# A change to a kernel

A Trainium2 kernel in raw Bass. Each change is traced through the code before it is run; then its result is given, and at the end why.

## The inputs

From the reference program:

~~~python
D_MODEL = 2048
BATCH = 1
SEQ = 256
DEPTH = 1
MEM_LEN = 256
EPS = 1e-6
NEG_INF = -1e30
ROPE_THETA = 500000.0
Q_BLOCK = 128
DA_HEADS = 8
DA_DK = 64
DA_DV = 2 * DA_DK
NSA_HEADS = 16
NSA_GROUPS = 4
NSA_HPG = NSA_HEADS // NSA_GROUPS
NSA_DK = 64
CMP_LEN = 32
CMP_STRIDE = 16
CMP_HIDDEN = 128
SEL_LEN = 64
SEL_TOPK = 16
WINDOW = 512
FORCE_BONUS = 100.0
ROPE_DIM = DA_DK // 4
X_HEADS = 4
X_DH = 128
PEER_HEADS = 8
PEER_NKEYS = 128
PEER_EXPERTS = PEER_NKEYS * PEER_NKEYS
PEER_DQ = 256
PEER_TOPK = 16
PEER_CHUNK = 128
SPLIT_SIZES = (DA_HEADS * 2 * DA_DK, DA_HEADS * 2 * DA_DK, DA_HEADS * DA_DV,
               NSA_HEADS * NSA_DK, 6 * NSA_GROUPS * NSA_DK, NSA_HEADS * 3, 2 * D_MODEL)
IN_COLS = sum(SPLIT_SIZES)
SPLIT_POINTS = [int(o) for o in np.cumsum(SPLIT_SIZES)[:-1]]
kernel_name = 'hybrid_diffattn_nsa_peer_block'
~~~

The reference program's inputs, by name, type and shape:

~~~text
x: float32 [1, 256, 2048]
mem: float32 [1, 256, 2048]
positions: int32 [1, 256]
norm_mix_g: float32 [1, 2048]
w_in: float32 [1, 2048, 9776]
da_lambda_q1: float32 [1, 64]
da_lambda_k1: float32 [1, 64]
da_lambda_q2: float32 [1, 64]
da_lambda_k2: float32 [1, 64]
da_subln_g: float32 [1, 128]
nsa_cmp_pos: float32 [1, 32, 64]
nsa_cmpk_w1: float32 [1, 2048, 128]
nsa_cmpk_w2: float32 [1, 128, 64]
nsa_cmpv_w1: float32 [1, 2048, 128]
nsa_cmpv_w2: float32 [1, 128, 64]
w_branch_da: float32 [1, 1024, 2048]
w_branch_nsa: float32 [1, 1024, 2048]
w_out: float32 [1, 2048, 2048]
norm_x_g: float32 [1, 2048]
norm_mem_g: float32 [1, 2048]
w_xq: float32 [1, 2048, 512]
w_xkv: float32 [1, 2048, 1024]
w_xo: float32 [1, 512, 2048]
norm_ffn_g: float32 [1, 2048]
peer_wq: float32 [1, 2048, 2048]
peer_keys1: float32 [1, 128, 128]
peer_keys2: float32 [1, 128, 128]
peer_u: float32 [1, 16384, 2048]
peer_v: float32 [1, 16384, 2048]
norm_final_g: float32 [2048]
~~~

## The kernel

This version passes the check below. Parts that the changes do not touch are left out, as marked.

~~~python
import math
from contextlib import ExitStack
import numpy as np
import concourse.bass as bass
from concourse import mybir
F32 = mybir.dt.float32
U32 = mybir.dt.uint32
I32 = mybir.dt.int32
F32R = mybir.dt.float32r
ALU = mybir.AluOpType
ACT = mybir.ActivationFunctionType
AX = mybir.AxisListType
P = 128
D = 2048
S = 256
C = S // P
KT = D // P
NW = 512
PIECES = 8
KS = KT // PIECES
# ... lines 21 to 29 left out
NG_COLS = N_H * 3
# ... lines 31 to 38 left out
X_H, X_DH = 4, 128
X_SCALE = X_DH ** -0.5
PH, PK, NKEYS = 8, 16, 128
UNITS = PH * C
HW = 2 * NKEYS
HK = KS * NW // HW
HP = PIECES // 2
T_KV, T_QKV, T_NG, T_BG, T_BR, T_WO, T_XQ, T_XO, T_PQ = 0, 2, 13, 14, 22, 26, 30, 31, 32
N_TILES = 36
N_QKV, N_BG, N_BR, N_WO, N_PQ = 11, 8, 4, 4, 4
A_PQ = T_XO
H_MEM, H_X, H_OT, H_MIX, H_X2, H_OX, H_X3 = 0, 8, 16, 24, 32, 40, 42
# ... lines 51 to 59 stand in the diff
LAG = 2
# ... lines 61 to 66 stand in the diff
def raw_slot(g):
    if g < 2 * HP:
        return 11 + g
    return g if g < 11 else (g - 11) % 8
# ... lines 71 to 84 left out
        self.eng, self.sem, self.n, self.var, self.per = eng, sem, 0, None, 0
# ... lines 86 to 95 left out
def block_program(nc, x, mem, positions, norm_mix_g, w_in, lq1, lk1, lq2, lk2, subln_g, cmp_pos, ck1, ck2,
# ... lines 97 to 99 left out
    with ctx:
        def sb(name, shape, dt=F32):
            return ctx.enter_context(nc.sbuf_tensor(name, shape, dt))
        def sem(name):
            return ctx.enter_context(nc.semaphore(name))
# ... lines 105 to 127 left out
        xn3 = xn3_t[:, :, :]
# ... lines 129 to 143 left out
        later = big[:, 4 * D:4 * D + 6144]
        xf = big[:, 7 * D:9 * D].rearrange("p (k s) -> p k s", k=KT)
# ... lines 146 to 156 left out
        kT = arena[:, 1024:1280]
        Sc, Pr, at = ([m[:, f:f + 1024].rearrange("p (b n) -> p b n", b=2) for m in (arena, later)] for f in (1536, 2560, 3584))
        dqk = arena[:, 4608:5120].rearrange("p (c t n) -> p c t n", c=C, t=2)
# ... lines 160 to 165 stand in the diff
        raw_pieces = [wq[:, s, :, :] for s in range(8)] + [later[:, f:f + KS * NW].rearrange("p (k n) -> p k n", k=KS) for f in (2048, 3072, 5120)] + [wb[:, s, :, :] for s in range(8)]
        scores = later[:, 0:UNITS * 256]
        qpT = later[:, 4096:5120].rearrange("p (j s) -> p j s", j=4)
        half_mix = big[:, 2048:2560]
        vmem = sb("vmem", [P, C, NW])
        kxT = sb("kxT", [P, X_H, S])
# ... lines 172 to 198 left out
        sums = sb("sums", [P, 6, 4])
        rec = sb("rec", [P, 8])
# ... lines 201 to 209 left out
        kxT_flat = kxT[:, :, :].rearrange("p h s -> p (h s)")
        wk = vmem_flat[:, 0:256].rearrange("p (t n) -> p t n", t=2)
        wk2 = vmem_flat[:, 256:512]
        top = sb("top", [P, 2, PK])
        topi = sb("topi", [P, 2, PK], U32)
        topf = sb("topf", [P, 2, PK])
        cand = vmem_flat[:, 512:768].rearrange("p (a b) -> p a b", a=PK)
        sc16 = sb("sc16", [P, PK])
        ci = sb("ci", [P, PK], U32)
# ... lines 219 to 234 left out
        B = [psum[:, n * NW:(n + 1) * NW] for n in range(8)]
# ... lines 236 to 251 left out
        tp_ready = [sem(f"tp_ready{b}") for b in range(2)]
        tp_free = [sem(f"tp_free{b}") for b in range(2)]
        consts_ready, sq_done, ms_done, rstd_done, xn_done = map(sem, ("consts_ready", "sq_done", "ms_done", "rstd_done", "xn_done"))
        dve_steps, act_steps, pool_steps = map(sem, ("dve_steps", "act_steps", "pool_steps"))
        angle_ready, sin_done, rope_done = map(sem, ("angle_ready", "sin_done", "rope_done"))
        lam_in, lam_exp = sem("lam_in"), sem("lam_exp")
        cmp_staged, blk_ready, hid_ready, hid_done, cmp_ready, cmp_done = map(sem, ("cmp_staged", "blk_ready", "hid_ready", "hid_done", "cmp_ready", "cmp_done"))
        staged, sc_ready, sc_free, nm_ready, exp_done = map(sem, ("staged", "sc_ready", "sc_free", "nm_ready", "exp_done"))
        da_ready, pt_ready, at_ready, pv_ready, ev_done = map(sem, ("da_ready", "pt_ready", "at_ready", "pv_ready", "ev_done"))
        dT_ready, dT_free, nqT_ready, nqT_free, kT_ready, kT_free, cs_ready, cs_free, pcT_ready, pcT_free = map(sem, (
            "dT_ready", "dT_free", "nqT_ready", "nqT_free", "kT_ready", "kT_free", "cs_ready", "cs_free", "pcT_ready", "pcT_free"))
        cm_ready, cexp_done, cp_ready = map(sem, ("cm_ready", "cexp_done", "cp_ready"))
        subln_sq, subln_ms, subln_rstd, subln_done, mix_ready, h_done = map(sem, ("subln_sq", "subln_ms", "subln_rstd", "subln_done", "mix_ready", "h_done"))
        idx_ready, idx_v_ready = map(sem, ("idx_ready", "idx_v_ready"))
        pool_turns, pe_turns, dve_turns = map(sem, ("pool_turns", "pe_turns", "dve_turns"))
        u_landed = [sem(f"u_landed{r}") for r in range(RING)]
        v_landed = [sem(f"v_landed{r}") for r in range(RING)]
        dot_done, v_used, route_scores, route_exp, gelu_done, ga_ready, diag_ready, vacc_free, y_done = map(
# ... lines 270 to 276 stand in the diff
        def last_slot(j):
            return (v_ring, u_ring)[j % 2][:, j % (2 * RING) // 2, :]
        def last_landed(eng, j):
            r, turn = j % (2 * RING) // 2, j // (2 * RING) + 1
# ... lines 281 to 288 left out
        def head_wide(piece):
            return piece.rearrange("p k n -> p (k n)").rearrange("p (k n) -> p k n", k=HK)
# ... lines 291 to 296 left out
        def _(sp):
            def mem_quarter(q):
                cols = slice(q * NW, (q + 1) * NW)
                sp.dma_start(mn[:, :, cols], mem_v[:, :, cols]).then_inc(mem_landed[q], 16)
# ... lines 301 to 350 left out
            def raw_piece(g):
                s = raw_slot(g)
                if g < 2 * HP:
                    src = pq_heads[g % HP][:, :, g // HP * HW:(g // HP + 1) * HW]
                    dst = head_wide(raw_pieces[s])
                else:
                    tile, n = 1 + (g - 2 * HP) // PIECES, g % PIECES
                    src = pq[n][:, :, tile * NW:(tile + 1) * NW]
                    dst = raw_pieces[s]
                sp.dma_start(dst, src).then_inc(wq_landed[s], 16)
            for n in range(PIECES):
                load(n, T_XQ, xq[n])
            sp.wait_ge(w_used, T_XQ * PIECES + WR)
            for g in range(HP):
                raw_piece(g)
            for i in range(WR):
                sp.wait_ge(w_split, T_XQ * PIECES + WR + i + 1 + WR)
                xo_piece(i)
            for i in range(WR, PIECES):
                sp.wait_ge(w_used, T_XQ * PIECES + WR + (i - WR) // 2 + 1 + WR)
                xo_piece(i)
            sp.wait_ge(w_used, T_XO * PIECES + WR)
            sp.dma_start(grow, norm_ffn_g[0].partition_broadcast(P)).then_inc(grow_landed, 16)
            for g in range(HP, 2 * HP):
                raw_piece(g)
# ... lines 376 to 383 stand in the diff
                    sp.wait_ge(xo_done, X_H + (g - 11) // 2 + 1)
                else:
                    sp.wait_ge(wq_used, g - 7)
                raw_piece(g)
            sp.wait_ge(wq_used, RAWS)
            sp.dma_start(gfin[:, :], norm_final_g.partition_broadcast(P)).then_inc(gfin_landed, 16)
            sp.wait_ge(y_done, 1)
            last_landed(sp, PK - 2)
            sp.dma_start(out_v[:, 0, :], xn3[:, 0, :]).then_inc(out_landed, 16)
            for n in range(2):
                for q, ready, count in ((n, y_act, n + 1), (n + 2, y_done, n + 2)):
                    sp.wait_ge(ready, count)
                    sp.dma_start(out_v[:, 1, q * NW:(q + 1) * NW], xn3[:, 1, q * NW:(q + 1) * NW]).then_inc(out_landed, 16)
            sp.wait_ge(out_landed, 16 * 5)
        @block.gpsimd
        def _(pool):
# ... lines 400 to 463 left out
            def fetch_u(u, j, par):
                r = j % RING
                pool.wait_ge(dot_done, u * 16 + (j + 1))
                if not isinstance(u, int):
                    pool.sem_inc(pool_turns, 1)
                nc.gpsimd.indirect_dma_start(u_ring[:, r, :], None, peer_u[0],
                                             bass.IndirectOffsetOnAxis(ap=idx_u[par][:, j:j + 1], axis=0)).then_inc(u_landed[r], 16)
# ... lines 471 to 482 left out
            def fetch_last(j):
# ... lines 484 to 488 left out
                else:
                    pool.wait_ge(v_added, k - RING + 1)
                nc.gpsimd.indirect_dma_start(last_slot(j), None, peer_v[0],
                                             bass.IndirectOffsetOnAxis(ap=idx_v[1][:, j:j + 1], axis=0)
                                             ).then_inc((v_landed, u_landed)[j % 2][k % RING], 16)
            def both_rows(u, par, more=True):
                for j in range(PK):
# ... lines 496 to 501 left out
                    else:
                        if j + U_LEAD == PK:
                            pool.wait_ge(v_used, UNITS * 16 + (RING - 32))
# ... lines 505 to 507 left out
            def step(u, par, more=True):
                pool.wait_ge(v_used, u * 16 + (RING - 32))
                pool.sem_inc(pool_turns, 1)
                keep_indices(u - 1, 1 - par)
                both_rows(u, par, more)
            pool.wait_ge(idx_first, 1)
# ... lines 514 to 539 stand in the diff
                if j % 2 == 0:
                    if ahead == PK:
                        pool.wait_ge(idx_ready, 4)
                    fetch_u(2 + ahead // PK, ahead % PK, ahead // PK)
                    ahead += 1
# ... lines 545 to 557 left out
        def _(pe):
            def tp_begin(n):
                pe.wait_ge(tp_free[n % 2], n // 2 + 1)
                return B[2 + n % 2]
            def evacuated(n):
                pe.wait_ge(tp_free[n % 2], n // 2 + 2)
# ... lines 564 to 568 left out
            def transposes(n, tiles):
                bank = tp_begin(n)
                pe.sem_inc(pe_turns, 1)
                transpose_all(bank, tiles).then_inc(tp_ready[n % 2], 1)
            def part(tile, acc, n, lhs, bank=0, first=0, final=PIECES - 1, cols=NW):
                pe.wait_ge(w_split, tile * PIECES + (n + 1 + WR))
                for c in range(C):
                    if n == first:
                        pe.wait_ge((acc_free if bank == 0 else nacc_free)[c], acc + 1)
                    for k in range(KS):
                        hi, lo = (lhs[:, t, (n - first) * KS + k, c * P:(c + 1) * P] for t in range(2))
                        w_h, w_l = (ws[:, n % WR, t, k, 0:cols] for t in range(2))
                        dst = B[bank + c][:, 0:cols]
# ... lines 582 to 632 left out
            for n in range(PIECES):
# ... lines 634 to 636 left out
                for k in range(KS):
                    kk = n * KS + k
                    w_h, w_l = (ws[:, n % WR, t, k, 0:NG_COLS] for t in range(2))
                    dst = B[0][0:NG_COLS, 0:S]
# ... lines 641 to 684 left out
            with pe.Fori(0, N_G) as g:
                for j in range(2):
                    step = g * 2 + j
                    U = [g * 12 + (6 * j + u) for u in range(6)]
# ... lines 689 to 831 left out
            def qx_transposes(c):
                pe.wait_ge(act_steps, 5 + 2 * c)
# ... lines 834 to 845 left out
            def XS(v):
                c, hp = v // 2, v % 2
                for m in range(2):
                    last = nc.tensor.matmul(B[X_BANKS[v]][:, m * S:(m + 1) * S], qxT[:, 2 * hp + m, c * P:(c + 1) * P],
                                            kxT[:, 2 * hp + m, :], start=True, stop=True)
                last.then_inc(sc_ready, 1)
# ... lines 852 to 880 stand in the diff
                                            start=(k == 0), stop=(k == X_H - 1))
                    if k == X_H - 1:
# ... lines 883 to 893 stand in the diff
                    kk = n * HK + k
                    last = nc.tensor.matmul(B[c][:, 0:HW], xf[:, kk, c * P:(c + 1) * P], head_wide(raw_pieces[raw_slot(n)])[:, k, :],
                                            start=(kk == 0), stop=(kk == KT - 1))
                if c == 1:
                    last.then_inc(wq_used, 1)
                elif n == HP - 1:
                    last.then_inc(acc0_ready, 1)
            def h0_transposes(c):
                pe.wait_ge(act_steps, 8 + c)
                transposes(G_H0T[c], [(stage_b[:, c, t * P:(t + 1) * P], t * P) for t in range(2)])
            def h0_scores(c):
                evacuated(G_H0T[c])
                bank = tp_begin(G_H0S[c])
# ... lines 907 to 924 stand in the diff
            def h1_scores():
                evacuated(G_H1T)
                bank = tp_begin(G_H1S)
                for c in range(C):
                    for half in range(2):
                        last = nc.tensor.matmul(bank[:, (2 * c + half) * P:(2 * c + half + 1) * P],
                                                qpT[:, 2 + half, c * P:(c + 1) * P], keysT[:, half, :],
                                                start=True, stop=True)
                last.then_inc(tp_ready[1], 1)
            def raw_tile_piece(i, n):
                g = 2 * HP + (i - 1) * PIECES + n
                pe.wait_ge(wq_landed[raw_slot(g)], 16 * raw_turn(g))
                if n == 0 and i == 1:
                    pe.wait_ge(act_steps, 9)
                for c in range(C):
                    if n == 0 and i > 1:
                        pe.wait_ge(acc_free[c], i + A_PQ + 1)
                    for k in range(KS):
                        last = nc.tensor.matmul(B[c], xf[:, n * KS + k, c * P:(c + 1) * P], raw_pieces[raw_slot(g)][:, k, :],
                                                start=(n == 0 and k == 0), stop=(n == PIECES - 1 and k == KS - 1))
                    if c == C - 1:
                        last.then_inc(wq_used, 1)
                    elif n == PIECES - 1:
                        last.then_inc(acc0_ready, 1)
# ... lines 949 to 954 left out
            def tile_scores(i):
                for c in range(C):
                    pe.wait_ge(tp_free[c], i * 2 + GQ // 2 + 2)
                for hh in range(2):
# ... lines 959 to 963 left out
                    last.then_inc(tp_ready[hh], 1)
            def v_slot(u, c, j, first=False, final=False):
                r = j % RING
                pe.wait_ge(v_landed[r], u * 64 + 16 * (j // RING + 1))
# ... lines 968 to 976 left out
            pe.wait_ge(sc_free, 48 + LAG)
            for c in range(C):
                pe.wait_ge(nacc_free[c], 1 + N_BR)
# ... lines 980 to 1024 stand in the diff
            for i in range(1, N_PQ):
                for n in range(2 if i == 1 else 0, PIECES):
                    raw_tile_piece(i, n)
# ... lines 1028 to 1038 left out
            for c in range(C):
                pe.wait_ge(acc_free[c], A_PQ + N_PQ + 1)
                pe.wait_ge(tp_free[c], (GQ + 14) // 2 + 2)
# ... lines 1042 to 1054 left out
        def _(act):
            A = nc.scalar.activation
# ... lines 1057 to 1083 left out
            def four(n):
                return B[2 + n % 2].rearrange("p (t s) -> p t s", t=4)
# ... lines 1086 to 1097 left out
            def evac(n, dst, src):
                act.wait_ge(tp_ready[n % 2], n // 2 + 1)
                A(dst, src, ACT.Copy).then_inc(tp_free[n % 2], 1)
# ... lines 1101 to 1172 left out
            def x_exps(v):
                act.wait_ge(nm_ready, 48 + v + 1)
                act.wait_ge(pt_ready, 48 + v + 1)
                for m in range(2):
                    last = A(Pr[1][:, v % 2, m * S:(m + 1) * S], B[X_BANKS[v]][:, m * S:(m + 1) * S], ACT.Exp,
                             scale=X_SCALE, bias=x_nmx[:, v, m:m + 1], accum_out=sums[:, v, 1 + m:2 + m])
                last.then_inc(exp_done, 1)
            def copy_pt(U, u, nt, x=0):
                act.wait_ge(pt_ready, U + 1 + LAG)
                act.wait_ge(pv_ready, U + 1)
                A(at[x][:, u % 2, 0:nt * P], B[6][:, 0:nt * P], ACT.Copy).then_inc(at_ready, 1)
            with act.Fori(0, N_G) as g:
                for j in range(2):
                    step = g * 2 + j
                    U = [g * 12 + (6 * j + u) for u in range(6)]
# ... lines 1188 to 1243 left out
            def x2_hi(i):
                for c in range(C):
                    act.wait_ge(tp_ready[c], i + (G_X2 // 2 + 1))
                    A(xr2[:, 0, bass.ds(i * 4, 4), c * P:(c + 1) * P], four(c), ACT.Copy).then_inc(hi_done, 1)
# ... lines 1248 to 1266 left out
            def x_query(c):
                copy_acc(c, T_XQ, T_XQ, stage_b[:, c, :], 2)
                act.wait_ge(acc_free[c], T_XQ + 2)
                act.sem_inc(act_steps, 2)
# ... lines 1271 to 1279 stand in the diff
                A(stage_b[:, c, :], h[:, c, q * NW:(q + 1) * NW], ACT.Square, accum_out=h_ssq[:, c, q:q + 1]).then_inc(h_sq, 1)
                act.wait_ge(h_sq, 4 * c + q + 1)
            x_query(0)
            x_query_T(0)
            x_exps(0), x_exps(1)
            x_query(1)
# ... lines 1286 to 1302 stand in the diff
                        act.wait_ge(acc0_ready, i + (A_PQ + 1))
                    else:
                        act.wait_ge(wq_used, i * PIECES + 2 * HP)
                    A(stage_b[:, c, :], B[c], ACT.Copy, scale=rstd[:, 6 + c:7 + c]).then_inc(acc_free[c], 1)
                    act.wait_ge(acc_free[c], i + (A_PQ + 2))
                    act.sem_inc(act_steps, 1)
                for c in range(C):
                    act.wait_ge(tp_ready[c], i * 2 + (GQ // 2 + 1))
                    A(qpT[:, :, c * P:(c + 1) * P], four(c), ACT.Copy).then_inc(tp_free[c], 1)
                for hh in range(2):
                    act.wait_ge(tp_ready[hh], i * 2 + (GQ // 2 + 2))
                    A(scores[:, bass.ds(i * 1024 + 512 * hh, 512)] if not isinstance(i, int) else scores[:, i * 1024 + 512 * hh:i * 1024 + 512 * hh + 512],
                      B[2 + hh], ACT.Copy).then_inc(tp_free[hh], 1)
            def route_softmax(u):
                act.wait_ge(route_scores, u + 1)
                A(ex[:, :], sc16[:, :], ACT.Exp, bias=nsc[:, :], accum_out=exs[:, 0:1]).then_inc(route_exp, 1)
            def h0_query(c):
                if c == 0:
                    act.wait_ge(acc0_ready, A_PQ + 1)
                else:
                    act.wait_ge(wq_used, HP)
# ... lines 1324 to 1341 stand in the diff
            for c in range(C):
                act.wait_ge(acc_free[c], A_PQ + 2)
            act.sem_inc(act_steps, 1)
            evac(G_H1T, qpT[:, 2:4, :], B[2].rearrange("p (t s) -> p t s", t=2))
            evac(G_H1S, scores[:, 2 * HW:4 * HW], B[3])
            route_softmax(1)
            query_tile(1)
            def gelu(par, u):
                act.wait_ge(dot_done, u * 16 + (16 + RING))
                A(act_u[:, :], dots[:, par, :], ACT.Gelu, scale=rstd[:, 6 + par:7 + par]).then_inc(gelu_done, 1)
            def diagonals(par, u, js):
                for j in js:
# ... lines 1354 to 1361 stand in the diff
            gelu(1, 1)
            diagonals(0, 0, range(RING, 12))
            route_softmax(3)
# ... lines 1365 to 1379 left out
            def last_diagonals(ps):
                for p in ps:
                    act.wait_ge(v_used, (UNITS - 1) * 16 + (p + 1))
                    A(diag[:, p % RING, :], ident[:, :], ACT.Copy, scale=ga[:, 1, 2 * p:2 * p + 1]).then_inc(diag_ready, 1)
# ... lines 1384 to 1396 left out
        def _(dve):
# ... lines 1398 to 1562 left out
            with dve.Fori(0, N_G) as g:
                link.loop(g, ATT_STEPS)
                for j in range(2):
                    step = g * 2 + j
                    U = [g * 12 + (6 * j + u) for u in range(6)]
# ... lines 1568 to 1704 left out
            def XEV(v):
                c, hp, bank = v // 2, v % 2, B[5 if v == 1 else 7]
                dve.wait_ge(pv_ready, 48 + v + 1 + LAG)
                link(V.reciprocal(rec[:, 2 * v:2 * v + 2], sums[:, v, 1:3]))
                V.tensor_tensor(ox[:, c, 256 * hp:256 * hp + 256].rearrange("p (m d) -> p m d", m=2), bank[:, 0:256].rearrange("p (m d) -> p m d", m=2),
                                rec[:, 2 * v:2 * v + 2].unsqueeze(2).broadcast_to([P, 2, P]), ALU.mult).then_inc(ev_done, 1)
# ... lines 1711 to 1717 stand in the diff
                V.tensor_scalar(x_nmx[:, v, :], x_max[:, v, :], -X_SCALE, None, ALU.mult).then_inc(nm_ready, 1)
            def xo_out(p):
# ... lines 1720 to 1726 stand in the diff
            def mean_h(c):
                dve.wait_ge(h_sq, 4 * c + 3)
                link(V.reduce_sum(h_msq[:, c, 0:1], h_ssq[:, c, 0:3], axis=AX.X))
                link(V.tensor_scalar(h_msq[:, c, 1:2], h_msq[:, c, 0:1], 1.0 / D, EPS, ALU.mult, ALU.add))
                dve.wait_ge(h_sq, 4 * c + 4)
                V.scalar_tensor_tensor(out=msq[:, 6 + c:7 + c], in0=h_ssq[:, c, 3:4], scalar=1.0 / D, in1=h_msq[:, c, 1:2],
                                       op0=ALU.mult, op1=ALU.add).then_inc(ms_done, 1)
            def best8(src, vals, ids):
                dve.sem_inc(dve_turns, 1)
                link(V.max(vals[:, 0:8], src))
                dve.sem_inc(dve_turns, 1)
            def next8(src, scratch, vals, ids):
                link(V.match_replace(scratch, vals[:, 0:8], src, -3.0e38))
                dve.sem_inc(dve_turns, 1)
                link(V.max(vals[:, 8:16], scratch))
                dve.sem_inc(dve_turns, 1)
                link(V.max_index(ids[:, 8:16], vals[:, 8:16], scratch))
            def candidates():
                halves = [(wk[:, t, :], wk2[:, t * P:(t + 1) * P], top[:, t, :], topi[:, t, :]) for t in range(2)]
                dve.sem_inc(dve_turns, 1)
                for src, scratch, vals, ids in halves:
                    last = V.max(vals[:, 0:8], src)
                link(last)
                dve.sem_inc(dve_turns, 1)
                for src, scratch, vals, ids in halves:
                    V.max_index(ids[:, 0:8], vals[:, 0:8], src)
                for src, scratch, vals, ids in halves:
                    last = V.match_replace(scratch, vals[:, 0:8], src, -3.0e38)
                link(last)
                dve.sem_inc(dve_turns, 1)
                for src, scratch, vals, ids in halves:
                    last = V.max(vals[:, 8:16], scratch)
                link(last)
                dve.sem_inc(dve_turns, 1)
                for src, scratch, vals, ids in halves:
                    last = V.max_index(ids[:, 8:16], vals[:, 8:16], scratch)
                link(last)
                V.tensor_copy(topf[:, :, :], topi[:, :, :])
                link(V.tensor_tensor(cand[:, :, :], top[:, 0, :].unsqueeze(2).broadcast_to([P, PK, PK]),
                                     top[:, 1, :].unsqueeze(1).broadcast_to([P, PK, PK]), ALU.add))
            cand_flat = cand[:, :, :].rearrange("p a b -> p (a b)")
            def decode(u, par, cols, ready):
                n = cols.stop - cols.start
                V.tensor_scalar(ab[:, 0, cols], ci[:, cols], 4, None, ALU.logical_shift_right)
                link(V.tensor_scalar(ab[:, 1, cols], ci[:, cols], PK - 1, None, ALU.bitwise_and))
                link(V.tensor_copy(abf[:, :, cols], ab[:, :, cols]))
                for t in range(2):
                    last = V.tensor_tensor(onehot[:, t, cols, :], abf[:, t, cols].unsqueeze(2).broadcast_to([P, n, PK]),
                                           iota16[:, :].unsqueeze(1).broadcast_to([P, n, PK]), ALU.is_equal)
# ... lines 1776 to 1787 left out
                    dve.wait_ge(idx_v_ready, u - 1)
                V.scalar_tensor_tensor(out=idx_u[par][:, cols], in0=e12[:, 0, cols], scalar=float(NKEYS), in1=e12[:, 1, cols],
                                       op0=ALU.mult, op1=ALU.add).then_inc(ready, 1)
            def max_score():
                V.tensor_scalar(nsc[:, :], sc16[:, 0:1], -1.0, None, ALU.mult).then_inc(route_scores, 1)
            def route_keys(src):
                link(V.tensor_copy(wk[:, :, :].rearrange("p t n -> p (t n)"), src))
                candidates()
            def route_pairs(u, par):
                dve.wait_ge(route_exp, u)
                best8(cand_flat, sc16, ci)
                V.max_index(ci[:, 0:8], sc16[:, 0:8], cand_flat)
                next8(cand_flat, wk2[:, :], sc16, ci)
# ... lines 1801 to 1809 stand in the diff
                decode(0, 0, slice(0, 8), idx_first)
            def first_route_rest():
                next8(cand_flat, wk2[:, :], sc16, ci)
                max_score()
                decode(0, 0, slice(8, PK), idx_ready)
            def route_weights(u, par):
                dve.wait_ge(route_exp, u + 1)
                link(V.reciprocal(exs[:, 1:2], exs[:, 0:1]))
                link(V.tensor_scalar(gw[:, par, :], ex[:, :], exs[:, 1:2], None, ALU.mult))
            XMX(0), XMX(1)
# ... lines 1820 to 1836 stand in the diff
                dve.wait_ge(dot_done, u * 16 + (j + RING))
                V.scalar_tensor_tensor(out=product, in0=u_ring[:, r, :], scalar=1.0, in1=xn3[:, par, :], op0=ALU.mult, op1=ALU.mult,
# ... lines 1839 to 1842 left out
                    dve.wait_ge(diag_ready, u * 16 - 16)
                V.tensor_tensor(ga[:, par, :], act_u[:, :], gw[:, par, :], ALU.mult).then_inc(ga_ready, 1)
# ... lines 1845 to 1854 stand in the diff
                if j == 12:
                    route_weights(1, 1)
            def step(u, par, route_next, weigh_last=True):
                for j in range(PK):
                    dot(u, par, j)
                    if route_next and j == 3:
                        route_keys(scores[:, bass.ds(u * 256 + 256, 256)] if not isinstance(u, int) else scores[:, u * 256 + 256:u * 256 + 512])
                    if route_next and j == 5:
# ... lines 1863 to 1869 stand in the diff
            dve.wait_ge(tp_free[1], G_H1S // 2 + 2)
            step(1, 1, True, False)
            step(2, 0, True, False)
            weigh(2, 0)
            for hh in range(2):
                dve.wait_ge(tp_free[hh], (GQ + 14) // 2 + 2)
# ... lines 1876 to 1885 left out
            def add_slot(k):
# ... lines 1887 to 1890 left out
                V.scalar_tensor_tensor(out=h[:, 1, :], in0=last_slot(j), scalar=ga[:, 1, j:j + 1], in1=h[:, 1, :],
                                       op0=ALU.mult, op1=ALU.add).then_inc(v_added, 1)
# ... lines 1893 to 1954 left out
~~~

## The check

Each version is built for the chip and then run in the instruction-level simulator with its race detector on. The run must end, and the outputs must be finite and agree with the reference within bounds. A version can fail by a data race, a semaphore race, a deadlock, NaN or inf, wrong values, a read of memory that it has not written, or a refusal by the build. The simulator fills memory that was never written with NaN and refuses most reads of bytes that still belong to an earlier tile.

## Change 1, to the kernel above

~~~diff
--- before.py
+++ after.py
@@ -51,9 +51,9 @@
 N_MEM, N_X, N_X2, N_X3 = 0, 8, 16, 24
 G_MEM, G_POS, G_KEYS, G_MK, G_X, G_CMP, G_NG, G_ATT = 0, 8, 9, 10, 12, 20, 24, 26
 G_OT = G_ATT
-G_MIX, G_X2, G_QX, G_OX, G_X3 = (G_OT + n for n in (8, 16, 24, 26, 28))
-G_H0T, G_H0S = (G_X3 + 4, G_X3 + 10), (G_X3 + 5, G_X3 + 11)
-G_H1T, G_H1S = G_X3 + 12, G_X3 + 13
+G_MIX, G_X2, G_QX = (G_OT + n for n in (8, 16, 24))
+G_OX, G_X3, G_H0T, G_H0S = ((G_QX + n, G_QX + m) for n, m in ((2, 9), (3, 10), (7, 14), (8, 15)))
+G_H1T, G_H1S = G_QX + 16, G_QX + 17
 GQ = G_H1S + 1 - 4
 T_CMP = T_QKV + K_CMP // NW
 ATT_STEPS, ROUTE_STEPS = 56, 17
@@ -61,6 +61,7 @@
 RING = 4
 S_BANK = (4, 2)
 X_BANKS = (4, 5, 0, 1)
+XO_BANK = (4, 5, 4, 5, 6, 7, 1, 0)
 U_LEAD = 4
 QR = 19
 RAWS = 2 * HP + (N_PQ - 1) * PIECES
@@ -160,6 +161,7 @@
         nqs = arena[:, 5120:5632].rearrange("p (c t k d) -> p c t k d", c=C, t=2, k=2)
         kks = arena[:, 1280:1536].rearrange("p (c k d) -> p c k d", c=C, k=2)
         pcT = arena[0:N_CMP, 5632:6144].rearrange("p (t s) -> p t s", t=2)
+        x_at = [later[:, f:f + 512] for f in (3584, 2048)]
         qxT = later[:, 0:1024].rearrange("p (h s) -> p h s", h=X_H)
         oxT = later[:, 1024:2048].rearrange("p (h s) -> p h s", h=X_H)
         ox = later[:, 4608:5632].rearrange("p (c n) -> p c n", c=C)
@@ -270,7 +272,7 @@
             sem, ("dot_done", "v_used", "route_scores", "route_exp", "gelu_done", "ga_ready", "diag_ready", "vacc_free", "y_done"))
         wq_landed = [sem(f"wq_landed{r}") for r in range(QR)]
         wq_used = sem("wq_used")
-        xo_done, xo_free, h_sq, idx_first = sem("xo_done"), sem("xo_free"), sem("h_sq"), sem("idx_first")
+        xo_done, xo_free, h_sq, idx_first, rec_ready = map(sem, ("xo_done", "xo_free", "h_sq", "idx_first", "rec_ready"))
         h_last = sem("h_last")
         y_act, pre_done = sem("y_act"), sem("pre_done")
         v_added, last_sq, last_ms, last_rstd = map(sem, ("v_added", "last_sq", "last_ms", "last_rstd"))
@@ -376,8 +378,8 @@
             sp.wait_ge(ev_done, 48 + X_H + 1)
             for g in range(2 * HP, 2 * HP + 2):
                 raw_piece(g)
-            for b in range(2):
-                sp.wait_ge(tp_ready[b], (G_OX + b) // 2 + 1)
+            for n in G_OX:
+                sp.wait_ge(tp_ready[n % 2], n // 2 + 1)
             raw_piece(2 * HP + 2)
             for g in range(11, RAWS):
                 if g < 19:
@@ -514,26 +516,28 @@
             for j in range(RING):
                 fetch_u(0, j, 0)
             rsqrt(3, 1)
+            for j in range(RING, 8):
+                fetch_u(0, j, 0)
             pool.wait_ge(idx_ready, 1)
             keep_indices(0, 0)
-            for j in range(RING, 10):
+            for j in range(8, 12):
                 fetch_u(0, j, 0)
             pool.wait_ge(wq_used, 2 * HP)
             for j in range(RING):
                 fetch_v(0, j, 0)
-            for j in range(10, PK):
+            for j in range(12, PK):
                 fetch_u(0, j, 0)
             pool.wait_ge(idx_ready, 2)
             keep_indices(1, 1)
             for j in range(PK):
                 fetch_u(1, j, 1)
             pool.wait_ge(idx_ready, 3)
-            for j in range(U_LEAD):
+            for j in range(2 * RING):
                 fetch_u(2, j, 0)
-            ahead = U_LEAD
+            ahead = 2 * RING
             for j in range(RING, PK):
                 fetch_v(0, j, 0)
-                if (j - RING) % 3 != 2:
+                if j % 3 == 0:
                     fetch_u(2, ahead, 0)
                     ahead += 1
             for j in range(PK):
@@ -852,29 +856,33 @@
             def XT(v):
                 probs_T(48 + v, v, 4, exp_done, 48 + v + 1 + LAG, 1)
             def XV(v):
-                hp, a, bank = v % 2, at[1][:, v % 2, :], B[5 if v == 1 else 7]
+                hp, a, bank = v % 2, x_at[v % 2], B[5 if v == 1 else 7]
                 values(48 + v, [(bank[:, m * P:(m + 1) * P],
                                  [(a[:, (2 * m + kc) * P:(2 * m + kc + 1) * P], vmem[:, kc, (2 * hp + m) * P:(2 * hp + m + 1) * P]) for kc in range(2)])
                                 for m in range(2)], evs=48 if v == 1 else None)
             def ox_transposes(c):
                 pe.wait_ge(ev_done, 48 + 2 * c + 2 + 1)
-                transposes(G_OX + c, [(ox[:, c, t * P:(t + 1) * P], t * P) for t in range(X_H)])
+                transposes(G_OX[c], [(ox[:, c, t * P:(t + 1) * P], t * P) for t in range(X_H)])
             def xo_pass(p, ks=range(X_H)):
                 c, n = p // X_H, p % X_H
-                dst = B[4 + p % 2 if c == 0 else p]
+                dst = B[XO_BANK[p]]
                 for k in ks:
                     piece = 2 * n + k // KS
                     if k == 0:
                         if n == 0:
-                            evacuated(G_OX + c)
+                            evacuated(G_OX[c])
                         if p == 1:
                             pe.wait_ge(ev_done, 48 + 2 + 1)
-                        elif 2 <= p < 6:
+                        elif p in (2, 3):
                             pe.wait_ge(xo_free, p - 1)
+                        elif p == 4:
+                            pe.wait_ge(at_ready, 48 + X_H + 1)
+                        elif p == 5:
+                            pe.wait_ge(ev_done, 48 + X_H + 1)
                         elif p == 6:
-                            pe.wait_ge(at_ready, 48 + X_H + 1)
+                            pe.wait_ge(exp_done, 48 + X_H + LAG)
                         elif p == 7:
-                            pe.wait_ge(ev_done, 48 + X_H + 1)
+                            pe.wait_ge(act_steps, 8)
                     if c == 0 and k % KS == 0:
                         pe.wait_ge(wq_landed[piece], 16)
                     last = nc.tensor.matmul(dst, oxT[:, k, c * P:(c + 1) * P], raw_pieces[piece][:, k % KS, :],
@@ -883,11 +891,11 @@
                         last.then_inc(xo_done, 1)
             def x3_transposes(q, c):
                 pe.wait_ge(xn_done, N_X3 + 4 * c + q + 1)
-                transposes(G_X3 + 6 * c + q, [(xn3[:, c, (4 * q + t) * P:(4 * q + t + 1) * P], t * P) for t in range(4)])
+                transposes(G_X3[c] + q, [(xn3[:, c, (4 * q + t) * P:(4 * q + t + 1) * P], t * P) for t in range(4)])
             def h0_piece(n, c):
                 if c == 0:
                     pe.wait_ge(wq_landed[raw_slot(n)], 16)
-                evacuated(G_X3 + 6 * c + n)
+                evacuated(G_X3[c] + n)
                 if n == 0:
                     pe.wait_ge(exp_done, 48 + X_H + LAG)
                 for k in range(HK):
@@ -907,18 +915,19 @@
                 for half in range(2):
                     last = nc.tensor.matmul(bank[:, half * P:(half + 1) * P], qpT[:, half, c * P:(c + 1) * P], keysT[:, half, :],
                                             start=True, stop=True)
-                last.then_inc(tp_ready[1], 1)
-            def h1_piece(n):
+                last.then_inc(tp_ready[G_H0S[c] % 2], 1)
+            def h1_piece(n, c):
                 g = HP + n
-                pe.wait_ge(wq_landed[raw_slot(g)], 16)
+                if c == 0:
+                    pe.wait_ge(wq_landed[raw_slot(g)], 16)
                 if n == 0:
-                    pe.wait_ge(xo_free, 6)
-                for c in range(C):
-                    for k in range(HK):
-                        kk = n * HK + k
-                        last = nc.tensor.matmul(B[4 + c][:, 0:HW], xf[:, kk, c * P:(c + 1) * P], head_wide(raw_pieces[raw_slot(g)])[:, k, :],
-                                                start=(kk == 0), stop=(kk == KT - 1))
-                last.then_inc(wq_used, 1)
+                    pe.wait_ge(xo_free, 3 + c)
+                for k in range(HK):
+                    kk = n * HK + k
+                    last = nc.tensor.matmul(B[4 + c][:, 0:HW], xf[:, kk, c * P:(c + 1) * P], head_wide(raw_pieces[raw_slot(g)])[:, k, :],
+                                            start=(kk == 0), stop=(kk == KT - 1))
+                if c == 1:
+                    last.then_inc(wq_used, 1)
             def h1_transposes():
                 pe.wait_ge(act_steps, 10)
                 transposes(G_H1T, [(stage_b[:, c, HW + t * P:HW + (t + 1) * P], (2 * t + c) * P) for t in range(2) for c in range(C)])
@@ -980,45 +989,45 @@
             evacuated(G_QX)
             XS(0), XS(1)
             xq_piece(WR + 3, 1)
-            XT(0)
+            XT(0), XT(1), XV(0)
             qx_transposes(1)
-            XT(1), XV(0), XV(1)
+            XV(1)
             evacuated(G_QX + 1)
             for c in range(C):
                 pe.wait_ge(acc_free[c], T_XQ + 2)
-            XS(2), XS(3)
+            XS(2)
             ox_transposes(0)
-            xo_pass(0)
-            XT(2)
-            xo_pass(1, range(0, 2))
-            XT(3), XV(2)
-            xo_pass(1, range(2, 4))
-            XV(3)
+            XS(3)
+            xo_pass(0), xo_pass(1)
             x3_transposes(0, 0)
             xo_pass(2)
-            ox_transposes(1)
             x3_transposes(1, 0)
             xo_pass(3)
             x3_transposes(2, 0)
             h0_piece(0, 0), h0_piece(1, 0)
             x3_transposes(3, 0)
             h0_piece(2, 0), h0_piece(3, 0)
-            xo_pass(4, range(0, 1))
+            XT(2)
             h0_transposes(0)
-            xo_pass(4, range(1, 2))
+            XT(3)
             h0_scores(0)
-            xo_pass(4, range(2, 4)), xo_pass(5), xo_pass(6)
-            x3_transposes(0, 1)
-            xo_pass(7)
-            x3_transposes(1, 1)
-            x3_transposes(2, 1)
+            XV(2)
+            h1_piece(0, 0)
+            XV(3)
+            h1_piece(1, 0)
+            ox_transposes(1)
+            h1_piece(2, 0)
+            xo_pass(4), xo_pass(5), xo_pass(6), xo_pass(7)
+            for q in range(3):
+                x3_transposes(q, 1)
+            h1_piece(3, 0)
             h0_piece(0, 1), h0_piece(1, 1)
             x3_transposes(3, 1)
-            h0_piece(2, 1), h0_piece(3, 1), h1_piece(0)
+            h0_piece(2, 1), h0_piece(3, 1), h1_piece(0, 1), h1_piece(1, 1)
             h0_transposes(1)
-            h1_piece(1)
+            h1_piece(2, 1)
             h0_scores(1)
-            h1_piece(2), h1_piece(3), raw_tile_piece(1, 0)
+            h1_piece(3, 1), raw_tile_piece(1, 0)
             h1_transposes()
             raw_tile_piece(1, 1)
             h1_scores()
@@ -1271,9 +1280,9 @@
             def x_query_T(c):
                 evac(G_QX + c, qxT[:, :, c * P:(c + 1) * P], four(c))
             def ox_T(c):
-                evac(G_OX + c, oxT[:, :, c * P:(c + 1) * P], four(G_OX + c))
+                evac(G_OX[c], oxT[:, :, c * P:(c + 1) * P], four(G_OX[c]))
             def x3_T(q, c):
-                n = G_X3 + 6 * c + q
+                n = G_X3[c] + q
                 evac(n, xf[:, 4 * q:4 * q + 4, c * P:(c + 1) * P], four(n))
             def h_square(q, c):
                 act.wait_ge(h_done, 2 * N_WO + 4 * c + q + 1)
@@ -1286,17 +1295,14 @@
             x_query_T(1)
             ox_T(0)
             x_exps(2), x_exps(3)
-            copy_pt(50, 2, 4, 1)
-            copy_pt(51, 3, 4, 1)
             x3_T(0, 0)
             h_square(0, 0)
-            ox_T(1)
             x3_T(1, 0)
             h_square(1, 0)
             x3_T(2, 0)
             h_square(2, 0)
+            h_square(3, 0)
             x3_T(3, 0)
-            h_square(3, 0)
             def query_tile(i):
                 for c in range(C):
                     if c == 0:
@@ -1324,18 +1330,28 @@
                 act.wait_ge(rstd_done, norm_count(3, c))
                 A(stage_b[:, c, 0:HW], B[c][:, 0:HW], ACT.Copy, scale=rstd[:, 6 + c:7 + c]).then_inc(act_steps, 1)
             def h0_T(c):
-                evac(G_H0T[c], qpT[:, 0:2, c * P:(c + 1) * P], B[2][:, 0:2 * P].rearrange("p (t s) -> p t s", t=2))
+                evac(G_H0T[c], qpT[:, 0:2, c * P:(c + 1) * P], B[2 + G_H0T[c] % 2][:, 0:2 * P].rearrange("p (t s) -> p t s", t=2))
+            def x_out(v):
+                act.wait_ge(pv_ready, 48 + v + 1 + LAG)
+                act.wait_ge(rec_ready, v - 1)
+                for m in range(2):
+                    last = A(ox[:, 1, (2 * (v % 2) + m) * P:(2 * (v % 2) + m + 1) * P], B[7][:, m * P:(m + 1) * P], ACT.Copy,
+                             scale=rec[:, 2 * v + m:2 * v + m + 1])
+                last.then_inc(ev_done, 1)
             h0_query(0)
             h0_T(0)
+            x_out(2), x_out(3)
+            ox_T(1)
+            for q in range(3):
+                h_square(q, 1)
             for q in range(3):
                 x3_T(q, 1)
-                h_square(q, 1)
+            h_square(3, 1)
             x3_T(3, 1)
-            h_square(3, 1)
             route_softmax(0)
             h0_query(1)
             h0_T(1)
-            evac(G_H0S[1], scores[:, 256:512], B[3][:, 0:256])
+            evac(G_H0S[1], scores[:, 256:512], B[2 + G_H0S[1] % 2][:, 0:256])
             act.wait_ge(wq_used, 2 * HP)
             for c in range(C):
                 A(stage_b[:, c, HW:2 * HW], B[4 + c][:, 0:HW], ACT.Copy, scale=rstd[:, 6 + c:7 + c]).then_inc(acc_free[c], 1)
@@ -1354,8 +1370,8 @@
                     act.wait_ge(v_used, u * 16 + (j + 1))
                     A(diag[:, j % RING, :], ident[:, :], ACT.Copy, scale=ga[:, par, j:j + 1]).then_inc(diag_ready, 1)
             gelu(0, 0)
+            query_tile(2)
             route_softmax(2)
-            query_tile(2)
             act.wait_ge(ga_ready, 1)
             diagonals(0, 0, range(0, RING))
             query_tile(N_PQ - 1)
@@ -1711,7 +1727,7 @@
             def x_probs_T(v):
                 dve.wait_ge(pt_ready, 48 + v + 1 + LAG)
                 dve.wait_ge(pv_ready, 48 + v + 1)
-                V.tensor_copy(at[1][:, v % 2, :], B[6]).then_inc(at_ready, 1)
+                V.tensor_copy(x_at[v % 2], B[6]).then_inc(at_ready, 1)
             def XMX(v):
                 dve.wait_ge(sc_ready, 48 + v + 1 + LAG)
                 link(V.reduce_max(x_max[:, v, :], B[X_BANKS[v]].rearrange("p (m n) -> p m n", m=2), axis=AX.X))
@@ -1720,7 +1736,7 @@
                 c, n = p // X_H, p % X_H
                 dve.wait_ge(xo_done, p + 1)
                 cols = slice(n * NW, (n + 1) * NW)
-                V.tensor_tensor(h[:, c, cols], B[4 + p % 2 if c == 0 else p], h[:, c, cols], ALU.add).then_inc(xo_free, 1)
+                V.tensor_tensor(h[:, c, cols], B[XO_BANK[p]], h[:, c, cols], ALU.add).then_inc(xo_free, 1)
                 dve.wait_ge(xo_free, p + 1)
                 dve.sem_inc(h_done, 1)
                 V.tensor_tensor(xn3[:, c, cols], h[:, c, cols], grow[:, cols], ALU.mult).then_inc(xn_done, 1)
@@ -1801,9 +1817,9 @@
                 max_score()
                 decode(u, par, slice(0, PK), idx_ready)
             def first_route():
-                dve.wait_ge(tp_ready[1], G_H0S[0] // 2 + 1)
-                link(V.tensor_copy(wk[:, :, :].rearrange("p t n -> p (t n)"), B[3][:, 0:256]))
-                dve.sem_inc(tp_free[1], 1)
+                dve.wait_ge(tp_ready[G_H0S[0] % 2], G_H0S[0] // 2 + 1)
+                link(V.tensor_copy(wk[:, :, :].rearrange("p t n -> p (t n)"), B[2 + G_H0S[0] % 2][:, 0:256]))
+                dve.sem_inc(tp_free[G_H0S[0] % 2], 1)
                 candidates()
                 best8(cand_flat, sc16, ci)
                 link(V.max_index(ci[:, 0:8], sc16[:, 0:8], cand_flat))
@@ -1820,17 +1836,16 @@
             x_probs_T(0), x_probs_T(1)
             XEV(0), XEV(1), XMX(2), XMX(3)
             dve.wait_ge(grow_landed, 16)
-            xo_out(0)
-            XEV(2)
-            xo_out(1)
-            XEV(3)
-            xo_out(2), xo_out(3)
+            for p in range(X_H):
+                xo_out(p)
+            for v in (2, 3):
+                dve.wait_ge(exp_done, 48 + v + 1 + LAG)
+                V.reciprocal(rec[:, 2 * v:2 * v + 2], sums[:, v, 1:3]).then_inc(rec_ready, 1)
             mean_h(0)
+            x_probs_T(2), x_probs_T(3)
             first_route()
             for p in range(X_H, 2 * X_H):
                 xo_out(p)
-            mean_h(1)
-            first_route_rest()
             def dot(u, par, j):
                 r = j % RING
                 dve.wait_ge(u_landed[r], u * 64 + 16 * (j // RING + 1))
@@ -1845,10 +1860,14 @@
             dve.wait_ge(w_used, T_XO * PIECES + WR)
             for j in range(PK):
                 dot(0, 0, j)
+                if j == 0:
+                    mean_h(1)
                 if j == 1:
+                    first_route_rest()
+                if j == 3:
                     route_weights(0, 0)
                 if j == 7:
-                    dve.wait_ge(tp_free[1], G_H0S[1] // 2 + 2)
+                    dve.wait_ge(tp_free[G_H0S[1] % 2], G_H0S[1] // 2 + 2)
                     route_keys(scores[:, 256:512])
                 if j == 9:
                     route_pairs(1, 1)
@@ -1863,7 +1882,7 @@
                         route_pairs(u + 1, 1 - par)
                     if not weigh_last and j == 7:
                         weigh(u - 1, 1 - par)
-                    if route_next and j == 9:
+                    if route_next and j == (9 if weigh_last else 13):
                         route_weights(u + 1, 1 - par)
                 if weigh_last:
                     weigh(u, par)
~~~

### Trace

1. Hunks in order.
- Transpose numbers: `G_OX`, `G_X3` become pairs. G_QX = 50, so OX = (52, 59), X3 = (53, 60), H0T = (57, 64), H0S = (58, 65), H1T = 66, H1S = 67, GQ = 64.
- `XO_BANK` = (4,5,4,5,6,7,1,0) added.
- `x_at` = later[3584:4096] and later[2048:2560] added.
- Semaphore `rec_ready` added.
- SP waits on `tp_ready` of 52 and 59.
- Pool: order of u and v row fetches altered.
- PE: `XV` reads `x_at`; `xo_pass` gets new banks and waits; `h1_piece` is split by c; the main order puts `XT(2)`, `XT(3)`, `XV(2)`, `XV(3)` after the first head's scores.
- ACT: `copy_pt` for units 50 and 51 removed; `x_out` added (B7 times `rec` into `ox`); order altered; `query_tile(2)` before `route_softmax(2)`.
- DVE: `x_probs_T` goes to `x_at`, `xo_out` uses new banks, `first_route` reads B[2], `XEV(2)` and `XEV(3)` are replaced by reciprocals, and `mean_h(1)`, `first_route_rest` and `route_weights` move.

2. Transpose order on PE: 50, 51, `ox_transposes(0)` 52, `x3_transposes` 53, 54, 55, 56, then 57, 58, `ox_transposes(1)` 59, 60, 61, 62, 63, 64, 65, 66, 67. Each number occurs once and ascending. GQ was (54+13)+1-4 = 64 before, so it is unchanged. H0S[0] = 58 is in bank 2: `first_route` waits `tp_ready[0]` >= 30 and raises `tp_free[0]`. H0S[1] = 65 is in B[3], and `dots` wait `tp_free[1]` >= 34. These agree.

3. PSUM banks of `xo_pass`. p=0 in B4 follows `evacuated(52)`, after the exps of unit 0. p=1 waits `ev_done` 51, the evacuation of B5. p=2 and 3 wait `xo_free` 1 and 2. p=4 in B6 waits `at_ready` 53, p=5 in B7 waits `ev_done` 53 (`x_out(3)`), p=6 in B1 waits `exp_done` 54 (the reads of `XS(3)`). p=7 in B0 waits `act_steps` 8: `x_query` leaves 7 and `h0_query(0)` makes 8, after reading B0.
Is B1 rewritten by `h0_piece(0, 1)` before `xo_out(6)` reads it? `x3_transposes(2, 1)` stands before it and waits `xn_done` for c=1, q=2, which `xo_out(6)` raises after its `xo_free` wait. B0 is reused by `raw_tile_piece(1, 0)` after `x3_transposes(3, 1)`, which follows `xo_out(7)`. Both close.

4. `h1_piece(0, c)` writes B[4+c] and waits `xo_free` 3+c: 3 covers p=2 in B4, 4 covers p=3 in B5. `wq_used` rises only for c=1: four by `h0_piece(.,1)`, then four by `h1_piece(.,1)`; `h0_query(1)` waits 4 and the later copy waits 8. The c=0 pieces read xf columns 0:128, complete by then. Closed.

5. SBUF in `later`. qpT[:,0:2] is later[4096:4608]. The old at[1][:,1] lay there, and `x_at[1]` = later[2048:2560] avoids it. SP loads slots 8 and 9 (later[2048:4096]) after `ev_done` 53, so after `x_out(3)` and its `pv_ready` wait on `XV(3)`. Slot 10 (later[5120:6144]) overlaps ox and waits for transpose 59, the last reader. Reuse of `x_at[v % 2]`: `x_probs_T(2)` waits `pv_ready` 51, which is `XV(0)`; v=3 waits 52, `XV(1)`. Closed.

6. `rec` and `x_out`. DVE waits `exp_done` 53 and 54 before reading `sums`, then raises `rec_ready` to 1 and 2; ACT waits v-1 = 1 and 2. `x_out(2)` follows `h0_T(0)` on ACT, while `XV(2)` on PE needs only `x_probs_T(2)`. `XV(3)` reuses B7 and its wait lives in `values`, whose lines are left out; `x_out(2)` does not depend on `XV(3)`, so no cycle is visible.

7. What other memory does the moved `XV(2)` read? `XV` takes `vmem[:, kc, (2 * hp + m) * P:(2 * hp + m + 1) * P]`. For v=2, hp=0: vmem[:,0,0:256] and vmem[:,1,0:256]. For v=3, hp=1: columns 256:512 of both.
The routing scratch is there too: `wk = vmem_flat[:, 0:256]`, `wk2 = vmem_flat[:, 256:512]`, `cand = vmem_flat[:, 512:768]`. The definition of `vmem_flat` is left out, but the tile is [P, 2, 512] and its name parallels `kxT_flat`, printed as a flattening of kxT. So wk is vmem[:,0,0:256], wk2 is vmem[:,0,256:512] and cand is vmem[:,1,0:256].

8. Is the first scratch write ordered after `XV(2)`? The DVE sequence is now `mean_h(0)`, `x_probs_T(2), x_probs_T(3)`, `first_route()`. The latter begins `dve.wait_ge(tp_ready[G_H0S[0] % 2], G_H0S[0] // 2 + 1)`, i.e. `tp_ready[0]` >= 30, then `V.tensor_copy(wk...)`. On PE, `h0_scores(0)` raises that count, and only afterwards stands `XV(2)`, then `h1_piece(0, 0)`, then `XV(3)`.
Could another wait cover it? `x_probs_T(3)` waits `pt_ready` 54 (`XT(3)`, before `h0_scores(0)`) and `pv_ready` 52 (`XV(1)`). Neither names `XV(2)`, which raises `pv_ready` to 53, nor `XV(3)`, 54. The `mean_h(0)` waits concern `h_sq` and, through `link`, DVE's own steps. In the old order `XEV(2)` and `XEV(3)`, waiting `pv_ready` 53 and 54, stood on DVE before `first_route`; the diff removes them from that queue and places the waits on ACT in `x_out`. Nothing links ACT's `x_out` to DVE before `first_route`.

9. So the copy into wk is released by the very matmul after which PE goes on to read the same bytes as the moving operand of `XV(2)`. The Trainium skill's overview says that engines run in parallel and synchronize only through semaphores. `candidates()` then writes wk2 through `match_replace` while `XV(3)` may still be ahead, since `h1_piece(0, 0)`'s eight-matmul-long neighbourhood stands between: HK = 4 matmuls of h1 plus a possible wait for `x_out(2)`. `cand` overlaps `XV(2)`'s kc=1 half as well.
Correction to the count: `h1_piece(0, 0)` is 4 matmuls, not eight; the conclusion is unaffected.

10. Remaining places. Pool: `idx_first` makes columns 0:8 available, and u fetches 4..7 need only them. `rsqrt(3, 1)` needs `mean_h(1)`, which follows dot 0, whose row was fetched before; no cycle. The `ahead` count: 8 plus j = 6, 9, 12, 15 gives 12, as 4+8 did. `fetch_u(2, 7)` needs dot (2,3) and `fetch_u(2, 11)` needs dot (2,7), both before `weigh(1, 1)` in that step. SP's wait for `ev_done` 53 needs pieces 4..7, which are issued earlier. No deadlock appears before step 8's conflict.

11. Weighing. Banks, transpose counts and `later` regions close. The fault is the routing scratch in `vmem`, written by DVE in `first_route` with no order against PE's reads in `XV(2)` and `XV(3)`. The missing order exists on every schedule, so the race detector is expected to report it at wk against the matmul of `XV(2)`, before any wrong output is compared. Wrong values would be the secondary effect.

Verdict before the run: it fails with a data race (chance of passing: 4 in 100).

### Result

The version failed with a data race.

~~~text
RaceCondition: Single-core race (core 0)
WRITE(vmem) without proper synchronization with prior op READ(vmem) which is PE instruction #3775, but this WRITE is only synchronized with PE instructions through #3774.
Prior Instruction I-4314 :  PE Matmult out=[dt.float32@banks_set+3584:[[4096, 128], [1, 128]]] in=[dt.float32@vmem_set:[[1024, 128], [1, 128]], dt.float32@big_58_set+11776:[[19456, 128], [1, 128]]] start_tensor_calc=True stop_tensor_calc=False tile_size=(128, 128) tile_position=(0, 0) 
Current Instruction I-8094 : DVE TensorCopy wait:S[tp_ready0]>=30 out=[dt.float32@vmem_set:[[1024, 128], [1, 256]]] in=[dt.float32@banks_set+1024:[[4096, 128], [1, 256]]]  update:S[dve_steps]++1
~~~

## Trying a fix

Step 8 found this: matmul #3775 reads `vmem` columns 0:128, while the DVE TensorCopy into `wk`, released by `tp_ready0` >= 30, is ordered only through #3774. A repair must order `first_route` after `XV(3)` too, covering `wk2` and `cand`; waiting on DVE keeps the new PE order.

~~~diff
--- before.py
+++ after.py
@@ -1818,4 +1818,5 @@
                 decode(u, par, slice(0, PK), idx_ready)
             def first_route():
+                dve.wait_ge(pv_ready, 48 + X_H + LAG)
                 dve.wait_ge(tp_ready[G_H0S[0] % 2], G_H0S[0] // 2 + 1)
                 link(V.tensor_copy(wk[:, :, :].rearrange("p t n -> p (t n)"), B[2 + G_H0S[0] % 2][:, 0:256]))
~~~

`XV(3)` brings `pv_ready` to 48 + 4 + 2 = 54, after the last read of `vmem`. Before it, PE needs only `xo_free` 3, `x_probs_T(3)` and likely `x_out(2)`; the DVE work behind these precedes `first_route`, and ACT has `h0_T(0)` released already. The wait should close no cycle, and transpose 60 needs the bank only later. The main risk is a second race hidden by this one in left-out scratch or ring lines. Chance of passing: 82 in 100.

The patched version passed the check.

The pass confirms that, in the simulator, `pv_ready` 54 orders `first_route` after the reads and closes no cycle; the patched version was not run on a chip. It is a cure. The wait holds the copy into `wk` for `XV(3)` too, which only the writes to `wk2` need, and gives up routing beside `h1_piece(0, 0)`. The try's "covering `wk2` and `cand`" is false for `cand`: it is vmem[:,1,0:256], which `XV(2)` reads and `XV(3)` does not. Nor must all of `first_route` follow `XV(3)`: `wk` and `cand` need only `XV(2)`. The forecast's "PE needs only" is false: `h1_piece(0, 0)` also waits `wq_landed`. "likely `x_out(2)`" guessed at left-out lines of `values`.

## Why change 1 failed

The deciding rule is the Trainium skill's architecture overview: engines are independent and ordered only by semaphores, and unsynced concurrent access to the same memory is a real hazard. Before change 1, `XEV(2)` and `XEV(3)` waited for the value matmuls on DVE ahead of `first_route`. Later `route_keys` runs after it in DVE's queue. A chip may give `XV(2)` or `XV(3)` routing scores as values (not run).

The trace in hindsight. The forecast before the first run was right. Step 8 decided it, with step 7's overlap. Step 10 is false in "SP's wait for `ev_done` 53 needs pieces 4..7": `x_out(3)` needs `XV(3)`, which stands after `h1_piece(0, 0)` and before `h1_piece(1, 0)`, so of those only piece 4. Step 1 is false in placing `XT(2)` and `XT(3)` after the first head's scores: in the new PE order both stand before `h0_scores(0)`, and only `XV(2)` and `XV(3)` come after it, as step 8 uses. Step 9's "eight-matmul-long" is false and was corrected there; its 4 is right, as HK = 2 * 512 / 256 = 4 with KS = 16 / 8 = 2. Step 7 inferred `vmem_flat`, whose definition is left out; the message's write to `vmem_set` with 256 columns fits it. Step 6 is false in "needs only `x_probs_T(2)`": `XV(2)` stands behind `h0_scores(0)` in PE's queue, which waits for the evacuation by `h0_T(0)` on ACT; this adds no cycle. Step 6 left B[7]'s reuse to the unseen body of `values`. The pass of the patched version, with all lines of change 1 kept, supports the closings on banks, transpose counts, `later` and deadlock in the simulator.

To carry over. When instructions are moved later on one engine, or a wait for them leaves another engine's queue, list every buffer they read and check that each later write to those bytes on another engine is still ordered after them, directly or through other waits. A removed evacuation may have carried that order, as here for the scratch in `vmem`.
